# A change to a kernel

A Trainium2 kernel in Tile. Each change is traced through the code before it is run; then its result is given, and at the end why.

## The inputs

From the reference program:

~~~python
D_MODEL = 1024
BATCH = 1
SEQ = 256
DEPTH = 2
HEAD_DIM = 64
EPS = 1e-6
SWA_Q_HEADS = 8
SWA_KV_HEADS = 2
SWA_GROUP = SWA_Q_HEADS // SWA_KV_HEADS
WINDOW = 128
BLOCK = 128
SWA_WIDTH = SWA_Q_HEADS * HEAD_DIM
KV_WIDTH = SWA_KV_HEADS * HEAD_DIM
SSM_WIDTH = D_MODEL // 2
SSM_GROUP_CH = 16
SSM_GROUPS = SSM_WIDTH // SSM_GROUP_CH
SSM_STATE = 64
DT_MIN = 0.001
DT_MAX = 0.1
EVEN_IN = SWA_WIDTH + 2 * KV_WIDTH + SSM_WIDTH
EVEN_MIX = SWA_WIDTH + SSM_WIDTH
SB_HEADS = D_MODEL // HEAD_DIM
SB_WIDTH = SB_HEADS * HEAD_DIM
SB_BLOCK = 128
D_FF = -(-8 * D_MODEL // (3 * 256)) * 256
N_EVEN = (DEPTH + 1) // 2
N_ODD = DEPTH // 2
DEPTH_2 = 1
M_HEADS = 4
M_HEAD_DIM = 128
M_WIDTH = M_HEADS * M_HEAD_DIM
CONV_W = 4
CHUNK = 128
A_HEADS = 8
A_HEAD_DIM = 64
A_WIDTH = A_HEADS * A_HEAD_DIM
DIL_PATTERNS = ((128, 1), (512, 4), (2048, 16))
N_BUCKETS = 32
MAX_DISTANCE = 2048
MIX_WIDTH = M_WIDTH + A_WIDTH
IN_COLS = 3 * M_WIDTH + 2 * M_HEADS + 3 * A_WIDTH
PEER_HEADS = 8
def setup_inputs(seed=0):
    out = dict(first_inputs(seed))
    for name, value in second_inputs(seed + 1).items():
        if name != "x":
            out[name + "_2"] = value
    return out
def setup_inputs(seed=0):
    import zlib
    import numpy as np
    out = dict(_drawn_inputs(seed))
    spreads = {}
    factors = {'even_norm': 7.186,
     'q_norm': 8.0,
     'k_norm': 8.0,
     'sinks': 4.777,
     'ssm_a_re': 8.0,
     'ssm_b_re': 3.072,
     'ssm_b_im': 3.118,
     'ssm_c_re': 3.052,
     'ssm_c_im': 3.043,
     'ssm_b_glu': 8.0,
     'odd_norm': 4.078,
     'norm1_g_2': 4.67,
     'conv_b_2': 6.433,
     'ig_b_2': 200.0,
     'mh_norm_g_2': 8.0,
     'skip_m_2': 8.0,
     'qn_g_2': 8.0,
     'kn_g_2': 8.0,
     'norm2_g_2': 8.0,
     'w_query_2': 5.814,
     'sub_keys1_2': 5.986,
     'sub_keys2_2': 5.9,
     'expert_u_2': 6.449,
     'expert_v_2': 5.792}
    for name, (base, spread) in spreads.items():
        noise = np.random.default_rng([zlib.crc32(name.encode()), seed]).standard_normal(out[name].shape)
        drawn = base * np.exp(spread * noise) if base else spread * noise
        out[name] = __import__('jax').numpy.asarray(drawn.astype(out[name].dtype))
    for name, factor in factors.items():
        out[name] = (out[name] * factor).astype(out[name].dtype)
    return out
~~~

## The kernel

This version passes the check below. Parts that the changes do not touch are left out, as marked.

~~~python
import math
from contextlib import ExitStack
import numpy as np
import concourse.bass as bass
import concourse.tile as tile
from concourse import mybir
from concourse._compat import with_exitstack
F32 = mybir.dt.float32
F32R = mybir.dt.float32r
BF16 = mybir.dt.bfloat16
I32 = mybir.dt.int32
U32 = mybir.dt.uint32
AF = mybir.ActivationFunctionType
OP = mybir.AluOpType
AX = mybir.AxisListType
PSUM = bass.MemoryType.PSUM
DRAM = bass.MemoryType.DRAM
NEG = -1.0e30
# ... lines 19 to 40 left out
LC = 4
GAINS = ("even_norm", "ffn0", "odd_norm", "ffn1", "norm1", "norm2")
# ... lines 43 to 45 left out
def tile_kernel(ctx: ExitStack, tc: tile.TileContext, x, w, eu, ev, pp, cst, rows, ifb, wif, bias, wqk, subk, out, stage=99, dbg=None):
# ... lines 47 to 49 left out
    V = nc.vector
    G = nc.gpsimd
    T = nc.tensor
    S = nc.sync
    def act(o, i, f, **k):
        return A.activation(o, i, f, **k)
    def cp(o, i):
        return A.activation(o, i, AF.Copy)
    def tt(o, a, b, op, e=None):
        return (e or V).tensor_tensor(o, a, b, op=op)
    def mul(o, a, b, e=None):
        return tt(o, a, b, OP.mult, e)
    def add(o, a, b, e=None):
        return tt(o, a, b, OP.add, e)
    def sub(o, a, b, e=None):
        return tt(o, a, b, OP.subtract, e)
    def ts(o, a, s1, s2, op0, op1=None, e=None):
        if op1 is None:
            return (e or V).tensor_scalar(o, a, s1, None, op0=op0)
        return (e or V).tensor_scalar(o, a, s1, s2, op0=op0, op1=op1)
    def stt(o, a, s, b, op0, op1, **k):
        return V.scalar_tensor_tensor(o, a, s, b, op0=op0, op1=op1, **k)
    consts = ctx.enter_context(tc.tile_pool(name="consts", bufs=1))
    acts = ctx.enter_context(tc.tile_pool(name="acts", bufs=1))
    ring = ctx.enter_context(tc.tile_pool(name="ring", bufs=1))
    dram = ctx.enter_context(tc.tile_pool(name="dram", bufs=1, space=DRAM))
    psum = ctx.enter_context(tc.tile_pool(name="psum", bufs=1, space=PSUM))
    def bank(name="mm", bufs=4):
        return psum.tile([128, 512], F32, name=name, tag=name, bufs=bufs)
    class Stream:
# ... lines 80 to 83 left out
        def prefetch(self):
            self.ahead.append(self.load())
        def next(self):
            return self.ahead.pop(0) if self.ahead else self.load()
        def load(self):
            r = self.pool.tile([128, 1024], F32, name="raw", tag="raw", bufs=self.nraw)
            S.dma_start(r, self.ap[self.i])
            self.i += 1
            hi = ring.tile([128, 1024], F32R, name="whi", tag="whi", bufs=self.nh)
            lo = ring.tile([128, 1024], F32R, name="wlo", tag="wlo", bufs=self.nh)
# ... lines 94 to 96 left out
    def split(hi, lo, src, eng_hi="a"):
        if eng_hi == "a":
            cp(hi, src)
        else:
            V.tensor_copy(hi, src)
        sub(lo, src, hi.bitcast(F32))
# ... lines 103 to 105 left out
    wk = p1.enter_context(tc.tile_pool(name="wk", bufs=1))
# ... lines 107 to 123 left out
    ident = C("ident")
    def row_b(n, pool=None, q=None):
        a, b = RR[n]
        t = pool.tile([128, b - a], F32, name="row_" + n)
        (q or A).dma_start(t, bass.AP(tensor=rows.tensor, offset=rows.offset + a, ap=[[0, 128], [1, b - a]]))
        return t
    W = Stream(w, ring, 4, "w", 3)
# ... lines 131 to 138 left out
        V.tensor_copy(bfp(0), C("ident"))
# ... lines 140 to 142 left out
    def rsqrt(y, v, n, nm, pool=wk, e=G):
        u = pool.tile([128, n], F32, name=nm + "u", tag="rs_u%d" % n, bufs=2)
        ts(y.bitcast(I32), v.bitcast(I32), -0.5, float(0x5F3759DF), OP.mult, OP.add, e)
        for _ in range(3):
# ... lines 147 to 151 left out
    def transpose4(srcs, tag="mm"):
        p = bank(tag)
        for i, s_ in enumerate(srcs):
            T.transpose(p[:, i * 128:(i + 1) * 128], s_, ident)
        return p
    def prep(gain, acc=None):
        gi = GAINS.index(gain)
        ss = wk.tile([128, 4], F32, name="nss", tag="nss", bufs=2)
        pb = [bank() for _ in range(4)]
# ... lines 161 to 175 left out
        for j in range(2):
            for hf in range(2):
                sq = wk.tile([128, 512], F32, name="nsq", tag="nsq", bufs=1)
# ... lines 179 to 196 left out
    def mm_ws(p, hi, lo, off, kn, rh, rl, stride=128):
        seq = ((hi, rh), (lo, rh), (hi, rl))
        for a, (l, r) in enumerate(seq):
            for k in range(kn):
                T.matmul(p, l[:, off + k * stride:off + k * stride + 128], r[:, k, :],
                         start=(a == 0 and k == 0), stop=(a == 2 and k == kn - 1))
    def mm_xs(p, xhi, xlo, hi, lo, first, last):
        T.matmul(p, xhi, hi, start=first, stop=False)
        T.matmul(p, xlo, hi, start=False, stop=False)
        T.matmul(p, xhi, lo, start=False, stop=last)
    def xs_block(n=512, tag="mm"):
        ps = [bank(tag), bank(tag)]
        per = 1024 // n
        for u in range(8 // per):
            hi, lo = W.next()
# ... lines 212 to 218 left out
    def out_accum():
        return [[bank("acc", 4) for _ in range(2)] for _ in range(2)]
    def out_chunk(acc, oh, ol, first, last):
        out_chunks(acc, [(oh, ol)], first, last)
    def out_chunks(acc, os, first, last):
        ws = [W.next() for _ in os]
        for j in range(2):
            sl = slice(j * 128, (j + 1) * 128)
            for i, (oh, ol) in enumerate(os):
                hi, lo = ws[i]
                for hf in range(2):
                    c = slice(hf * 512, (hf + 1) * 512)
                    mm_xs(acc[j][hf], oh[:, sl], ol[:, sl], hi[:, c], lo[:, c], first and i == 0, last and i == len(os) - 1)
    def dump(n, ap):
        if n in dbg:
            S.dma_start(dbg[n], ap)
    def even_layer(_):
        es = ExitStack()
        sb = es.enter_context(tc.tile_pool(name="sb", bufs=1))
        at = st = sb
        ppb = st.tile([128, 1024], F32, name="ppb", tag="ppb")
        dbt = sb.tile([128, 8], F32, name="dbt")
        hmask = sb.tile([128, 2], F32, name="hmask")
        u4 = sb.tile([128, 16, 4, 64], F32, name="u4")
        G.memset(u4[:, :, 0:3, :], 0.0)
        bcd = [st.tile([128, 16, LC, 2, 16], F32, name="bcd%d" % i, tag="bcd%d" % i) for i in range(2)]
        for i in range(2):
            G.memset(bcd[i], 0.0)
        clr = sb.tile([128, 2, 16, LC, 2, 16], F32, name="clr")
        G.memset(clr, 0.0)
# ... lines 249 to 252 left out
        def exp_f32(o, x_):
# ... lines 254 to 257 left out
            ts(ni, r_, 1.0 / math.log(2.0), None, OP.mult)
            V.tensor_copy(nf, ni)
            stt(r_, nf, -0.693359375, r_, OP.mult, OP.add)
            stt(r_, nf, 0.693359375 - math.log(2.0), r_, OP.mult, OP.add)
            ts(sc_, nf, 8388608.0, 127.0 * 8388608.0, OP.mult, OP.add)
            ts(q_, r_, 1.0 / math.factorial(9), None, OP.mult)
            for i_ in range(8, 0, -1):
                stt(q_, q_, 1.0 / math.factorial(i_), r_, OP.add, OP.mult)
            stt(o, q_, 1.0, sc_.bitcast(F32), OP.add, OP.mult)
# ... lines 267 to 272 left out
        kf, rr, tmp = t16("kf"), t16("rr"), t16("tmp")
        ts(ki, ai, 1.0 / (2 * math.pi), None, OP.mult)
# ... lines 275 to 277 left out
        stt(rr, kf, -C1, ai, OP.mult, OP.add)
        stt(rr, kf, -C2, rr, OP.mult, OP.add)
        stt(rr, kf, -C3, rr, OP.mult, OP.add)
        ts(tmp, rr, math.pi, -2 * math.pi, OP.is_gt, OP.mult)
        add(rr, rr, tmp)
        ts(tmp, rr, -math.pi, 2 * math.pi, OP.is_lt, OP.mult)
        add(rr, rr, tmp)
        ts(rr, rr, 3.1415925, -3.1415925, OP.min, OP.max)
        sn, sh, cs = t16("sn"), t16("sh"), t16("cs")
        act(sn, rr, AF.Sin)
        act(sh, rr, AF.Sin, scale=0.5)
        mul(sh, sh, sh)
        ts(cs, sh, -2.0, 1.0, OP.mult, OP.add)
        def cmul(orr, oii, ar_, ai_, br_, bi_, shape, e=None):
            n_ = int(np.prod(shape[1:]))
            if e is G:
                b_ = st.tile([128, 4, 512], F32, name="cmG", tag="cmG")
                t = [b_[:, k, 0:n_] for k in range(4)]
            else:
                t = [st.tile([128, 1024], F32, name="cmV", tag="oq%d" % k)[:, 0:n_] for k in range(4)]
            if len(shape) == 3:
                t = [t_.rearrange("p (s q) -> p s q", s=shape[1]) for t_ in t]
# ... lines 300 to 304 left out
            sub(orr, t1, t2, e)
# ... lines 306 to 308 left out
        pr = st.tile([128, 16, LC + 1], F32, name="pr")
        pi = st.tile([128, 16, LC + 1], F32, name="pi")
# ... lines 311 to 314 left out
        for n in (1, 2):
            b3 = lambda t: t[:, :, n:n + 1].to_broadcast([128, 16, n])
            cmul(pr[:, :, n + 1:2 * n + 1], pi[:, :, n + 1:2 * n + 1], pr[:, :, 1:n + 1], pi[:, :, 1:n + 1],
                 b3(pr), b3(pi), [128, 16, n])
        lm1, den, wr, wi, t0, t1 = (t16(n) for n in ("lm1", "den", "wr", "wi", "t0", "t1"))
# ... lines 320 to 322 left out
        mul(t1, a_im, a_im)
        add(den, t0, t1)
        V.reciprocal(den, den)
        mul(t0, lm1, a_re)
        mul(t1, lim, a_im)
        add(t0, t0, t1)
        mul(wr, t0, den)
        t2, t3 = t16("t2"), t16("t3")
        mul(t2, lim, a_re)
        mul(t3, lm1, a_im)
        sub(t2, t2, t3)
        mul(wi, t2, den)
        W.prefetch()
        r = prep("even_norm")
        uP = sb.tile([128, 4, LC, 64], F32, name="uP")
        tc_ = lambda t: t.rearrange("p (c t) -> p t c", t=LC)
        pu = []
        for m in range(4):
            hi, lo = W.next()
            p = bank()
            mm_ws(p[:, :256], hi, lo, 0, 8, xh, xl)
            pu.append(p)
            if m == 0:
                continue
            if m == 1:
                rb = rows_of(r)
            for i in ((0, 1) if m == 1 else (m,)):
                mul(uP[:, i], tc_(pu[i][:, :256]), tc_(rb))
            if m == 1:
                S.dma_start(ppb, pp[:, PP["b_re"][0]:PP["c_im"][1]])
                S.dma_start(dbt, pp[:, PP["d"][0]:PP["bglu"][1]])
                S.dma_start(hmask, cst[:, CC["hmask"][0]:CC["hmask"][1]])
        dump("u", uP)
        ud = dram.tile([512, 256], F32, name="ud")
        S.dma_start(ud.rearrange("(m q) t -> q m t", m=4), uP.rearrange("q m t c -> q m (t c)"))
        uds = ud.rearrange("(s q) t -> q s t", q=32)
        for d_ in range(LC):
            (S if d_ % 2 else A).dma_start(u4[d_ * 32:(d_ + 1) * 32, :, d_:LC].rearrange("q s t c -> q s (t c)"),
                                           uds[:, :, 0:256 - 64 * d_])
        with tc.issue_after(last_dg[0].ins):
            ec = sb.tile([128, 16, 64], F32, name="ec")
            es_ = sb.tile([128, 16, 64], F32, name="es")
            zr, zi = cs, sn
            for n in range(2):
                nr, ni = t16("zr%d" % n), t16("zi%d" % n)
                cmul(nr, ni, zr, zi, zr, zi, [128, 16], G)
                zr, zi = nr, ni
            G.memset(ec[:, :, 0:1], 1.0)
            G.memset(es_[:, :, 0:1], 0.0)
            n = 1
            while n < 64:
                bz = lambda t: t[:, :, None].to_broadcast([128, 16, n])
                cmul(ec[:, :, n:2 * n], es_[:, :, n:2 * n], ec[:, :, 0:n], es_[:, :, 0:n], bz(zr), bz(zi), [128, 16, n], G)
                if n < 32:
                    nr, ni = t16("zr%d" % (10 + n)), t16("zi%d" % (10 + n))
                    cmul(nr, ni, zr, zi, zr, zi, [128, 16], G)
                    zr, zi = nr, ni
                n *= 2
# ... lines 381 to 389 stand in the diff
        bc = lambda t: t[:, :, None].to_broadcast([128, 16, 16])
        cmul(bbr, bbi, bc(wr), bc(wi), b_re, b_im, [128, 16, 16])
        cneg = st.tile([128, 16, 16], F32, name="cneg")
        ts(cneg, c_im, -1.0, None, OP.mult)
        def outer(outs, j0, terms, tags, e):
            bj = lambda t: t[:, :, j0:j0 + LC, None].to_broadcast([128, 16, LC, 16])
            bm = lambda t: t[:, :, None, :].to_broadcast([128, 16, LC, 16])
            for i, (p1_, m1_, p2_, m2_, op) in enumerate(terms):
                if tags is None:
                    b_ = st.tile([128, 2, 16, LC, 16], F32, name="cmG", tag="cmG")
                    q1, q2 = b_[:, 0], b_[:, 1]
                else:
                    q1, q2 = (st.tile([128, 16, LC, 16], F32, name="oq%d" % k, tag="oq%d" % (tags[i] + k)) for k in range(2))
                mul(q1, bj(p1_), bm(m1_), e)
                mul(q2, bj(p2_), bm(m2_), e)
                for h in range(2):
                    hs = slice(h * 64, (h + 1) * 64)
                    tt(outs[i][hs, :, :, h, :], q1[hs], q2[hs], op, e)
        outer(bcd, 0, ((pr, bbr, pi, bbi, OP.subtract), (pr, bbi, pi, bbr, OP.add)), (0, 2), V)
        outer([clr[:, i] for i in range(2)], 1, ((pr, c_re, pi, cneg, OP.add), (pr, cneg, pi, c_re, OP.subtract)), None, G)
# ... lines 410 to 511 stand in the diff
        return nxt
    def norm_heads(rq, ssv, ssq, r, n, pool, e):
        rbc = lambda t: t[:, :, None].to_broadcast([128, 2, n // 2])
        r2 = pool.tile([128, 2], F32, name="r2")
        mul(r2, r, r, e)
        s3 = ssv.rearrange("p (a b) -> p a b", a=2)
        mul(s3, ssq, rbc(r2), e)
        ts(ssv, ssv, 1.0 / 64, EPS, OP.mult, OP.add, e)
        rsqrt(rq, ssv, n, "q", pool, e)
# ... lines 521 to 588 stand in the diff
            pt = wk.tile([128, 8, 128], F32, name="pt", tag="nxn", bufs=2)
            for q in range(2):
                p = transpose4([sc[:, 4 * q + k, i * 128:(i + 1) * 128] for k in range(4)], tag)
                cp(pt[:, 4 * q:4 * q + 4], p.rearrange("p (h t) -> p h t", h=4))
            for h in range(8):
                T.matmul(po[:, h * 64:(h + 1) * 64], pt[:, h], v_t[:, i, kvof(h), :], start=(i == 0 and h == 0),
                         stop=(i == j), skip_group_check=True)
        o = sb.tile([128, 8, 64], F32, name="oatt", tag="oatt", bufs=2)
        mul(o, po.rearrange("p (h d) -> p h d", d=64), rd[:, :, None].to_broadcast([128, 8, 64]))
        p = transpose4([o[:, 2 * i:2 * i + 2].rearrange("p a b -> p (a b)") for i in range(4)], tag)
        split(oh[:, :, j * 128:(j + 1) * 128], ol[:, :, j * 128:(j + 1) * 128], p.rearrange("p (c t) -> p c t", c=4))
    def dil_attention(sb, qT, kT, v_t, oh, ol, bias_t, mult_t):
        for j in range(2):
            n = 128 * (j + 1)
            sc = sb.tile([128, 8, 256], F32, name="sc", tag="sc", bufs=1)
            for i in range(4):
                for a in range(2):
                    p = bank("acc", 4)
                    r = slice(a * 64, (a + 1) * 64)
                    T.matmul(p[:, :n], qT[r, i, j * 128:(j + 1) * 128], kT[r, i, :n], start=True, stop=True)
                    stt(sc[:, 2 * i + a, :n], p[:, :n], 0.125, bias_t[:, 2 * i + a, 256 - n:], OP.mult, OP.add)
            nm = sb.tile([128, 8], F32, name="nm", tag="nm", bufs=2)
            V.tensor_reduce(nm, sc[:, :, :n], axis=AX.X, op=OP.max, negate=True)
            den = sb.tile([128, 8], F32, name="den8", tag="den8", bufs=2)
            for h in range(8):
                act(sc[:, h, :n], sc[:, h, :n], AF.Exp, bias=nm[:, h:h + 1])
            mul(sc[:, :, :n], sc[:, :, :n], mult_t[:, None, 256 - n:].to_broadcast([128, 8, n]))
            V.tensor_reduce(den, sc[:, :, :n], axis=AX.X, op=OP.add)
            rd = sb.tile([128, 8], F32, name="rd", tag="rd", bufs=2)
            V.reciprocal(rd, den)
            attn_out(sb, j, sc, v_t, lambda h: h, rd, oh, ol, "acc")
    last_act = [None]
    def use_set(name):
        with tc.issue_after(last_act[0].ins):
            A.preload_act_table_set(name)
    def ffn(r, gain):
        es = ExitStack()
        sb = es.enter_context(tc.tile_pool(name="ff", bufs=1))
        acc = out_accum()
        pend = []
        for f in range(22):
            gh, gl = W.next()
            pg = bank()
            mm_ws(pg[:, :256], gh, gl, 0, 8, xh, xl)
            uh, ul = W.next()
            pu = bank()
            mm_ws(pu[:, :256], uh, ul, 0, 8, xh, xl)
            if f == 0:
                rb = rows_of(r)
            g_ = sb.tile([128, 256], F32, name="fg", tag="fg", bufs=2)
            mul(g_, pg[:, :256], rb)
            u_ = sb.tile([128, 256], F32, name="fu", tag="fu", bufs=2)
            mul(u_, pu[:, :256], rb)
            sg = sb.tile([128, 256], F32, name="fsg", tag="fsg", bufs=2)
            last_act[0] = act(sg, g_, AF.Silu)
            h = sb.tile([128, 256], F32, name="fh", tag="fh", bufs=2)
            mul(h, u_, sg)
            hh = sb.tile([128, 256], F32R, name="fhh", tag="fhh", bufs=4)
            hl = sb.tile([128, 256], F32R, name="fhl", tag="fhl", bufs=4)
            split(hh, hl, h)
            pend.append((hh, hl))
            if 1 <= f < 20:
                out_chunks(acc, [pend.pop(0)], f == 1, False)
        out_chunks(acc, pend, False, True)
        W.prefetch()
        nxt = prep(gain, acc)
        es.close()
        return nxt
    def odd_layer(r):
        es = ExitStack()
        sb = es.enter_context(tc.tile_pool(name="sbk", bufs=1))
        use_set("natural_log_exp_and_others")
        negtri, negone = load_c("negtri", sb), load_c("negone", sb)
        v_t = sb.tile([128, 2, 1024], F32, name="ov")
        for blk in range(2):
            ps = xs_block(512)
            for j in range(2):
                act(v_t[:, j, blk * 512:(blk + 1) * 512], ps[j], AF.Copy, scale=r[:, j:j + 1])
        rb = rows_of(r)
        acc = out_accum()
        pend = None
        for c in range(9):
            if c < 8:
                hi, lo = W.next()
                p = bank()
                mm_ws(p[:, :256], hi, lo, 0, 8, xh, xl)
                kT = sb.tile([128, 256], F32, name="okT", tag="okT", bufs=2)
                mul(kT, p[:, :256], rb)
                hi, lo = W.next()
                p = bank()
                mm_ws(p[:, :256], hi, lo, 0, 8, xh, xl)
                qT = sb.tile([128, 256], F32, name="oqT", tag="oqT", bufs=2)
                stt(qT, p[:, :256], 0.125, rb, OP.mult, OP.mult)
                ws = []
                for a in range(2):
                    r = slice(a * 64, (a + 1) * 64)
                    z = bank()
                    T.matmul(z[:, 0:256], kT[r, 0:128], qT[r, 0:256], start=True, stop=False, skip_group_check=True)
                    T.matmul(z[:, 256:384], kT[r, 128:256], qT[r, 128:256], start=False, stop=False, skip_group_check=True)
# ... lines 688 to 690 left out
                    act(e, e, AF.Exp, scale=-1.0)
                    act(e, e, AF.Ln, bias=1.0)
                    spl = sb.tile([128, 384], F32, name="ospl", tag="ospl", bufs=3)
                    stt(spl, zz, 0.0, e, OP.max, OP.add)
                    for o_ in (0, 256):
                        G.affine_select(spl[:, o_:o_ + 128], spl[:, o_:o_ + 128], pattern=[[1, 128]], compare_op=OP.is_gt,
                                        fill=0.0, base=0, channel_multiplier=-1)
                    T.matmul(zz, negtri, spl, start=False, stop=False, skip_group_check=True)
                    T.matmul(z[:, 128:256], negone, spl[:, 256:384], start=False, stop=False, skip_group_check=True)
                    for o_ in (0, 256):
                        T.matmul(z[:, o_:o_ + 128], bfp(0), bfp(1), start=False, stop=o_ == 256, skip_group_check=True)
                    wt = sb.tile([128, 384], F32, name="owt", tag="owt", bufs=4)
                    act(wt, zz, AF.Exp)
                    ws.append(wt)
                cur = ws
            if pend is not None:
                cc = c - 1
                po = bank()
                for a in range(2):
                    hc = slice((2 * cc + a) * 64, (2 * cc + a + 1) * 64)
                    o_ = po[a * 64:(a + 1) * 64]
                    T.matmul(o_[:, 0:256], v_t[:, 0, hc], pend[a][:, 0:256], start=True, stop=False, skip_group_check=True)
                    T.matmul(o_[:, 128:256], v_t[:, 1, hc], pend[a][:, 256:384], start=False, stop=True, skip_group_check=True)
                oh = sb.tile([128, 256], F32R, name="ooh", tag="ooh", bufs=2)
                ol = sb.tile([128, 256], F32R, name="ool", tag="ool", bufs=2)
                split(oh, ol, po[:, 0:256])
                out_chunk(acc, oh, ol, cc == 0, cc == 7)
            pend = cur if c < 8 else None
        W.prefetch()
        nxt = prep("ffn1", acc)
        es.close()
        return nxt
    def norm2():
        r = prep("norm2")
        rb = rows_of(r)
        for k in range(8):
            f = wk.tile([128, 256], F32, name="n2", tag="nxn", bufs=2)
            add(f, xh[:, k].bitcast(F32), xl[:, k].bitcast(F32))
            mul(f, f, rb)
            split(xh[:, k], xl[:, k], f)
    def mix2(r):
        es = ExitStack()
        sb = es.enter_context(tc.tile_pool(name="m2", bufs=1))
        exp4, reset = load_c("exp4", sb, 4), load_c("reset", sb, 4)
        cvt = sb.tile([128, 20], F32, name="cvt")
        S.dma_start(cvt, pp[:, PP["cw"][0]:PP["cb"][1]])
# ... lines 737 to 742 left out
        for m in range(4):
            hi, lo = W.next()
# ... lines 745 to 778 left out
        act(ab, ab, AF.Exp, scale=-1.0)
        act(ab, ab, AF.Ln, bias=1.0)
        stt(ls, fg, 0.0, ab, OP.min, OP.subtract)
        V.tensor_tensor_scan(bcum, reset, ls, 0.0, op0=OP.mult, op1=OP.add)
# ... lines 783 to 795 left out
        act(em, em, AF.Exp, scale=-1.0)
        act(iw, rM[:, 128:256], AF.Exp, scale=-1.0, bias=m1)
        act(w0, ra[:, 0:128], AF.Exp, bias=negM[:, 127:128])
        pc = bank()
        for i, s_ in enumerate((ra[:, 0:128], ra[:, 128:256], em[:, 0:128], em[:, 128:256], iw, w0)):
# ... lines 801 to 803 left out
        qT = sb.tile([128, 4, 256], F32, name="mqT")
        kT = sb.tile([128, 4, 256], F32, name="mkT")
# ... lines 806 to 819 left out
        da = das.enter_context(tc.tile_pool(name="da", bufs=1))
        bias_t = da.tile([128, 8, 256], F32, name="bias_t")
        S.dma_start(bias_t, bias)
        qn_g, kn_g = (row_b(n, da, S) for n in ("qn", "kn"))
        gqk = qn_g
        mul(gqk, qn_g, kn_g)
        qp = xs_block(512, "acc")
        kp = xs_block(512, "acc")
        ssq = da.tile([128, 2, 16], F32, name="ssq2")
        for j in range(2):
            sq = da.tile([128, 16, 64], F32, name="sq2", tag="sq2", bufs=1)
# ... lines 831 to 833 left out
        rq = da.tile([128, 32], F32, name="rq2")
        ssv = da.tile([128, 32], F32, name="ssv2")
        rq3 = norm_heads(rq, ssv, ssq, r, 32, da, V)
        aqT = da.tile([128, 4, 256], F32, name="aqT")
        akT = da.tile([128, 4, 256], F32, name="akT")
        for j in range(2):
            for which, ps, dst in ((0, qp, aqT), (1, kp, akT)):
                qn = da.tile([128, 8, 64], F32, name="qn2", tag="qn2", bufs=2)
# ... lines 842 to 876 left out
        for c in range(2):
            t0 = slice(c * 128, (c + 1) * 128)
            p = bank()
            for h in range(4):
                T.matmul(p[:, h * 128:(h + 1) * 128], exp4[:, h * 128:(h + 1) * 128], negM[:, t0], start=h == 0, stop=False,
                         skip_group_check=True)
# ... lines 883 to 936 left out
        acc = out_accum()
# ... lines 938 to 954 left out
        W.i = 216
        steps = []
    elif only is not None:
        W.i = W_START[only]
# ... lines 959 to 980 left out
    p2 = ctx.enter_context(tc.tile_pool(name="p2", bufs=1))
# ... lines 982 to 994 left out
    def q_step(m):
        hi, lo = W.next()
        p = bank()
        mm_ws(p[:, :256], hi, lo, 0, 8, xh, xl)
        qT = p2.tile([128, 256], F32, name="pqT", tag="cand", bufs=2)
# ... lines 1000 to 1003 left out
        sc = scs[:, m * 256:(m + 1) * 256].rearrange("p (j k) -> p j k", j=2)
# ... lines 1005 to 1035 left out
        V.tensor_reduce(gs, gt, axis=AX.X, op=OP.add)
# ... lines 1037 to 1050 left out
    def top_d(j, i, h):
        d_ = st_j[j]
        oh = p2.tile([128, 16, 16], F32, name="toh", tag="cand", bufs=2)
# ... lines 1054 to 1056 left out
    def top_e(j):
# ... lines 1058 to 1060 left out
        for i, s_ in enumerate((f(d_["e12"][:, 0]), f(d_["e12"][:, 1]), f(d_["gt"]))):
            T.transpose(p[:, i * 128:(i + 1) * 128], s_, ident)
        js = slice(j * 128, (j + 1) * 128)
# ... lines 1064 to 1070 left out
    def u_step(e):
        hi, lo = UW.next()
# ... lines 1073 to 1104 left out
        bg.append((2.4, lambda m=m: top_a(m)))
# ... lines 1106 to 1108 left out
        bg.append((0.2, lambda j=j: top_b0(j)))
        bg += [(2.0, lambda j=j, h=h: top_b(j, h)) for h in range(8)]
        bg.append((1.0, lambda j=j: top_c(j)))
        bg += [(1.0, lambda j=j, i=i, h=h: top_d(j, i, h)) for i in range(2) for h in range(8)]
        bg.append((0.3, lambda j=j: top_e(j)))
    UW = Stream(eu, ring, 4, "u", 3)
# ... lines 1115 to 1127 left out
    VW = Stream(ev, ring, 4, "u", 3)
    acc = out_accum()
# ... lines 1130 to 1132 left out
    for e in range(128):
        hi, lo = VW.next()
# ... lines 1135 to 1150 left out
def _xs(Wm, n=512):
    K, N = Wm.shape
    per = 1024 // n
# ... lines 1154 to 1187 left out
def pack(I):
    I = {k: np.asarray(v) for k, v in I.items()}
# ... lines 1190 to 1206 left out
    oq, ok, ov = _ws(od[:, :1024]), _ws(od[:, 1024:2048]), _xs(od[:, 2048:])
# ... lines 1208 to 1250 left out
    bias = np.where(ok_[:, None], I["rel_bias_2"][_bucket(d)].transpose(0, 2, 1), np.float32(NEG)).astype(np.float32)
# ... lines 1252 to 1256 left out
def kernel(**inputs):
# ... lines 1258 to 1262 left out
    for name in ORDER:
        a = packed[name]
        arrays[f"in_{name}_dram"] = a
        args.append(nc.dram_tensor(f"in_{name}_dram", a.shape, mybir.dt.from_np(a.dtype), kind="ExternalInput").ap())
# ... lines 1267 to 1271 left out
~~~

## The check

Each version is built for the chip and then run in the instruction-level simulator with its race detector on. The run must end, and the outputs must be finite and agree with the reference within bounds. A version can fail by a data race, a semaphore race, a deadlock, NaN or inf, wrong values, a read of memory that it has not written, or a refusal by the build. The simulator fills memory that was never written with NaN and refuses most reads of bytes that still belong to an earlier tile. Tile gives a tile its slot at its first write; tiles of one tag take their slots in the order in which the code first writes them, while other ready work may be reordered; a deadlock over slots is found when the kernel is built.

## Change 1, to the kernel above

~~~diff
--- before.py
+++ after.py
@@ -381,9 +381,9 @@
         qp = xs_block(512, "acc")
         kvp = xs_block(256, "acc")
         late_consts()
-        oh = at.tile([128, 4, 256], F32R, name="oh")
-        ol = at.tile([128, 4, 256], F32R, name="ol")
-        sw = swa_inputs(at, qp, kvp, r)
+        row_small = lambda n: row_b(n, sb, S)
+        qn_g, kn_g, sk = row_small("q_norm"), row_small("k_norm"), row_small("sinks")
+        mul(kn_g, qn_g, kn_g)
         b_re, b_im, c_re, c_im = (ppb[:, i * 256:(i + 1) * 256].rearrange("p (s q) -> p s q", s=16) for i in range(4))
         bbt = st.tile([128, 2, 16, 16], F32, name="bbt", tag="bbt")
         bbr, bbi = bbt[:, 0], bbt[:, 1]
@@ -410,102 +410,8 @@
         rho_t = sb.tile([128, 16, 64], F32, name="rho_t")
         cp(rho_t, rho[:, :, None].to_broadcast([128, 16, 64]))
         G.memset(rho_t[:, :, 0:1], 0.0)
-        bct = [[sb.tile([128, 8, 128], F32, name="bct%d%d" % (i, q), tag="oq%d" % (2 * i + q)) for q in range(2)]
-               for i in range(2)]
-        for q in range(4):
-            for i in range(2):
-                p = transpose4([bcd[i][:, 4 * q + k].rearrange("p j h q -> p (j h q)") for k in range(4)])
-                cp(bct[i][q // 2][:, 4 * (q % 2):4 * (q % 2) + 4, :], p.rearrange("p (s n) -> p s n", s=4))
-        f2 = lambda t: t.rearrange("p s c -> p (s c)")
-        hms = []
-        for half in range(2):
-            sr = slice(half * 8, half * 8 + 8)
-            sp = [bank(), bank()]
-            for s8 in range(8):
-                for i in range(2):
-                    T.matmul(sp[i][:, s8 * 64:(s8 + 1) * 64], bct[i][half][:, s8], u4[:, half * 8 + s8, LC - 1],
-                             start=True, stop=True)
-            ecf, esf, rhf = f2(ec[:, sr]), f2(es_[:, sr]), f2(rho_t[:, sr])
-            hm = sb.tile([128, 2, 8, 64], F32, name="hm", tag="oq%d" % half)
-            hms.append(hm)
-            V.memset(hm[:, :, :, 0:1], 0.0)
-            g_ = [wk.tile([128, 2, 512], F32, name="g", tag="nxn", bufs=2) for _ in range(2)]
-            g1, g2, g3, g4 = g_[0][:, 0], g_[0][:, 1], g_[1][:, 0], g_[1][:, 1]
-            mul(g1, sp[0], ecf)
-            mul(g2, sp[1], esf)
-            add(g1, g1, g2)
-            mul(g3, sp[1], ecf)
-            mul(g4, sp[0], esf)
-            sub(g3, g3, g4)
-            gr, gi = g2, g4
-            V.tensor_tensor_scan(gr, rhf, g1, 0.0, op0=OP.mult, op1=OP.add)
-            V.tensor_tensor_scan(gi, rhf, g3, 0.0, op0=OP.mult, op1=OP.add)
-            for i, (a_, b_, o_) in enumerate(((ecf, esf, OP.subtract), (esf, ecf, OP.add))):
-                mul(g1, gr, a_)
-                mul(g3, gi, b_)
-                v8 = lambda t: t.rearrange("p (s c) -> p s c", s=8)[:, :, 0:63]
-                tt(hm[:, i, :, 1:64], v8(g1), v8(g3), o_)
-        swa_sinks(at, *sw, oh, ol, (0,))
-        kt = sb.tile([128, 16, 32], F32, name="kt", tag="bbt")
-        p = bank()
-        for s_ in range(16):
-            for i in range(2):
-                T.matmul(p[:, s_ * 16:(s_ + 1) * 16], bcd[i][:, s_].rearrange("p j h q -> p (j h q)"),
-                         (c_re, cneg)[i][:, s_], start=i == 0, stop=i == 1)
-        mul(kt.rearrange("p s (h q) -> p s h q", h=2), p[:, 0:256].rearrange("p (s q) -> p s q", s=16)[:, :, None, :].to_broadcast([128, 16, 2, 16]),
-            hmask[:, None, :, None].to_broadcast([128, 16, 2, 16]))
-        swa_sinks(at, *sw, oh, ol, (1,))
-        yc = sb.tile([128, 16, 64], F32, name="yc", tag="cmG")
-        yT = sb.tile([128, 4, 256], F32, name="yT", tag="qT")
-        yg = sb.tile([128, 4, 256], F32, name="yg", tag="bcd0")
-        yhl = sb.tile([128, 2, 4, 256], F32R, name="yhl", tag="bcd1")
-        yh, yl = yhl[:, 0], yhl[:, 1]
-        yb = [bank(), bank()]
-        for mp in range(2):
-            for m in (2 * mp, 2 * mp + 1):
-                for q in range(4):
-                    T.matmul(yb[mp][q * 32:(q + 1) * 32, (m % 2) * 256:(m % 2 + 1) * 256], kt[:, 4 * m + q],
-                             u4[:, 4 * m + q].rearrange("p t c -> p (t c)"), start=m % 2 == 0, stop=False, skip_group_check=True)
-        for mp in range(2):
-            sr = slice(mp * 8, mp * 8 + 8)
-            m2 = slice(mp * 2, mp * 2 + 2)
-            p = bank()
-            for s8 in range(8):
-                s_ = mp * 8 + s8
-                for i in range(2):
-                    T.matmul(p[:, s8 * 64:(s8 + 1) * 64], clr[:, i, s_].rearrange("p j h q -> p (j h q)"), hms[mp][:, i, s8],
-                             start=i == 0, stop=i == 1)
-            cp(yc[:, sr], p.rearrange("p (s c) -> p s c", s=8))
-            y4 = yb[mp].rearrange("p (m t c) -> p m t c", m=2, t=LC)
-            for q in range(4):
-                for t_ in range(LC):
-                    T.matmul(y4[q * 32:(q + 1) * 32, :, t_], ident[:, t_ * 32:(t_ + 1) * 32], yc[:, mp * 8 + q:mp * 8 + 8:4],
-                             start=False, stop=t_ == LC - 1, skip_group_check=True)
-            for m in range(2 * mp, 2 * mp + 2):
-                stt(yT[:, m], uP[:, m].rearrange("p t c -> p (t c)"), dbt[:, m:m + 1], yb[mp][:, (m % 2) * 256:(m % 2 + 1) * 256],
-                    OP.mult, OP.add)
-            act(yg[:, m2], yT[:, m2], AF.Gelu_apprx_tanh)
-            split(yh[:, m2], yl[:, m2], yg[:, m2])
-        acc = out_accum()
-        out_chunks(acc, [(oh[:, k], ol[:, k]) for k in range(2)], True, False)
-        out_chunks(acc, [(oh[:, k], ol[:, k]) for k in range(2, 4)], False, False)
-        os_ = sb.tile([128, 4, 256], F32, name="os", tag="oq0")
-        soh = sb.tile([128, 4, 256], F32R, name="soh", tag="oq1")
-        sol = sb.tile([128, 4, 256], F32R, name="sol", tag="oq2")
-        sg4 = sb.tile([128, 4, 256], F32, name="sg", tag="oq3")
-        for m in range(4):
-            if m % 2 == 0:
-                hi, lo = W.next()
-            p = bank()
-            mm_ws(p[:, :256], hi, lo, (m % 2) * 512, 4, yh, yl)
-            sg = sg4[:, m]
-            act(sg, p[:, :256], AF.Sigmoid, bias=dbt[:, 4 + m:5 + m])
-            mul(os_[:, m].rearrange("p (c t) -> p t c", t=LC), yg[:, m].rearrange("p (t c) -> p t c", t=LC),
-                sg.rearrange("p (t c) -> p t c", t=LC))
-            split(soh[:, m], sol[:, m], os_[:, m])
-        dump("os", os_)
-        out_chunk(acc, soh[:, 0], sol[:, 0], False, False)
-        out_chunks(acc, [(soh[:, k], sol[:, k]) for k in range(1, 4)], False, True)
+        with tc.manual_schedule(engines={mybir.EngineType.PE, mybir.EngineType.DVE, mybir.EngineType.Activation}):
+            acc = even_core(sb, r, qp, kvp, kn_g, sk, bcd, bbt, c_re, cneg, clr, u4, uP, ec, es_, rho_t, hmask, dbt)
         W.prefetch()
         nxt = prep("ffn0", acc)
         es.close()
@@ -521,68 +427,280 @@
         rq3 = rq.rearrange("p (a b) -> p a b", a=2)
         mul(rq3, rq3, rbc(r), e)
         return rq3
-    def swa_inputs(at, qp, kvp, r):
-        row_small = lambda n: row_b(n, at, S)
-        qn_g, kn_g, sk = row_small("q_norm"), row_small("k_norm"), row_small("sinks")
-        mul(kn_g, qn_g, kn_g)
-        ssq = at.tile([128, 2, 10], F32, name="ssq")
-        v_t = at.tile([128, 2, 2, 64], F32, name="v_t")
-        for j in range(2):
-            sq = at.tile([128, 10, 64], F32, name="sq", tag="sc", bufs=1)
-            act(sq[:, 0:8], qp[j].rearrange("p (h d) -> p h d", d=64), AF.Square)
-            act(sq[:, 8:10], kvp[j][:, 0:128].rearrange("p (h d) -> p h d", d=64), AF.Square)
-            act(v_t[:, j], kvp[j][:, 128:256].rearrange("p (a d) -> p a d", a=2), AF.Copy, scale=r[:, j:j + 1])
+    def even_core(sb, r, qp, kvp, kn_g, sk, bcd, bbt, c_re, cneg, clr, u4, uP, ec, es_, rho_t, hmask, dbt):
+        H8 = lambda t: t.rearrange("p (h d) -> p h d", d=64)
+        oh = sb.tile([128, 4, 256], F32R, name="oh")
+        ol = sb.tile([128, 4, 256], F32R, name="ol")
+        ssq = sb.tile([128, 2, 10], F32, name="ssq")
+        v_t = sb.tile([128, 2, 2, 64], F32, name="v_t")
+        rq = sb.tile([128, 20], F32, name="rq")
+        ssv = sb.tile([128, 20], F32, name="ssv")
+        qT = sb.tile([128, 4, 256], F32, name="qT", tag="qT")
+        kT = sb.tile([128, 256], F32, name="kT")
+        at = [{}, {}]
+        def squares(j):
+            sq = sb.tile([128, 10, 64], F32, name="sq", tag="sc", bufs=1)
+            act(sq[:, 0:8], H8(qp[j]), AF.Square)
+            act(sq[:, 8:10], H8(kvp[j][:, 0:128]), AF.Square)
+            act(v_t[:, j], H8(kvp[j][:, 128:256]), AF.Copy, scale=r[:, j:j + 1])
             V.tensor_reduce(ssq[:, j], sq, axis=AX.X, op=OP.add)
-        rq = at.tile([128, 20], F32, name="rq")
-        ssv = at.tile([128, 20], F32, name="ssv")
-        rq3 = norm_heads(rq, ssv, ssq, r, 20, at, V)
-        qT = at.tile([128, 4, 256], F32, name="qT", tag="qT")
-        kT = at.tile([128, 256], F32, name="kT")
-        for j in range(2):
+        def heads(j, rq3):
+            qn = sb.tile([128, 8, 64], F32, name="qn", tag="oatt", bufs=2)
+            mul(qn, H8(qp[j]), rq3[:, j, 0:8, None].to_broadcast([128, 8, 64]))
+            kn = sb.tile([128, 2, 64], F32, name="kn", tag="kn", bufs=2)
+            mul(kn, H8(kvp[j][:, 0:128]), rq3[:, j, 8:10, None].to_broadcast([128, 2, 64]))
+            mul(kn, kn, kn_g[:, None, :].to_broadcast([128, 2, 64]))
+            at[j].update(qn=qn, kn=kn)
+        def heads_T(j):
             js = slice(j * 128, (j + 1) * 128)
-            qn = at.tile([128, 8, 64], F32, name="qn", tag="oatt", bufs=2)
-            mul(qn, qp[j].rearrange("p (h d) -> p h d", d=64), rq3[:, j, 0:8, None].to_broadcast([128, 8, 64]))
-            kn = at.tile([128, 2, 64], F32, name="kn", tag="kn", bufs=2)
-            mul(kn, kvp[j][:, 0:128].rearrange("p (h d) -> p h d", d=64), rq3[:, j, 8:10, None].to_broadcast([128, 2, 64]))
-            mul(kn, kn, kn_g[:, None, :].to_broadcast([128, 2, 64]))
-            p = transpose4([qn[:, 2 * i:2 * i + 2].rearrange("p a b -> p (a b)") for i in range(4)])
+            qn, kn = at[j]["qn"], at[j]["kn"]
+            p = transpose4([qn[:, 2 * i:2 * i + 2].rearrange("p a b -> p (a b)") for i in range(4)], "acc")
             act(qT[:, :, js], p.rearrange("p (c t) -> p c t", c=4), AF.Copy, scale=0.125)
-            p = bank()
+            p = bank("acc")
             T.transpose(p[:, :128], kn.rearrange("p a b -> p (a b)"), ident)
             cp(kT[:, js], p[:, :128])
-        return qT, kT, v_t, sk
-    def swa_sinks(at, qT, kT, v_t, sk, oh, ol, js_):
-        for j in js_:
+        def scores(j):
             n = 128 * (j + 1)
             js = slice(j * 128, (j + 1) * 128)
-            pb = [bank("acc", 4) for _ in range(4)]
-            mx = at.tile([128, 4, 2], F32, name="mx", tag="mx", bufs=2)
-            for b in range(2):
-                for a in range(2):
-                    p = pb[2 * b + a]
-                    r = slice(a * 64, (a + 1) * 64)
-                    for i in range(2):
+            nb = 2 * (j + 1)
+            per = 8 // nb
+            pb = [bank("acc") for _ in range(nb)]
+            for b in range(nb // 2):
+                for a_ in range(2):
+                    p = pb[2 * b + a_]
+                    rr = slice(a_ * 64, (a_ + 1) * 64)
+                    for i in range(per):
                         o = p[:, i * n:(i + 1) * n]
-                        T.matmul(o, qT[r, 2 * b + i, js], kT[r, :n], start=i == 0, stop=False, skip_group_check=True)
+                        T.matmul(o, qT[rr, per * b + i, js], kT[rr, :n], start=i == 0, stop=False, skip_group_check=True)
                         T.matmul(o, bfp(0), swab[:, 256 - n:], start=False, stop=True, skip_group_check=True)
-                    V.tensor_reduce(mx[:, 2 * b:2 * b + 2, a], p[:, 0:2 * n].rearrange("p (i s) -> p i s", i=2), axis=AX.X, op=OP.max)
+            at[j].update(pb=pb, n=n, per=per)
+        def smax(j):
+            n, per, pb = at[j]["n"], at[j]["per"], at[j]["pb"]
+            mx = sb.tile([128, 4, 2], F32, name="mx", tag="mx", bufs=2)
+            for k, p in enumerate(pb):
+                b, a_ = k // 2, k % 2
+                V.tensor_reduce(mx[:, per * b:per * b + per, a_], p[:, 0:per * n].rearrange("p (i s) -> p i s", i=per), axis=AX.X,
+                                op=OP.max)
             mx = mx.rearrange("p i a -> p (i a)")
             tt(mx, mx, sk, OP.max)
-            nm = at.tile([128, 8], F32, name="nm", tag="nm", bufs=2)
+            nm = sb.tile([128, 8], F32, name="nm", tag="nm", bufs=2)
             ts(nm, mx, -1.0, None, OP.mult)
-            den = at.tile([128, 8], F32, name="den8", tag="den8", bufs=2)
-            sc = at.tile([128, 8, 256], F32, name="sc", tag="sc", bufs=1)
+            e8 = sb.tile([128, 8], F32, name="e8", tag="e8", bufs=2)
+            add(e8, sk, nm)
+            at[j].update(nm=nm, e8=e8)
+        def exps(j):
+            n, per, pb, nm, e8 = (at[j][k] for k in ("n", "per", "pb", "nm", "e8"))
+            den = sb.tile([128, 8], F32, name="den8", tag="den8", bufs=2)
+            sc = sb.tile([128, 8, 256], F32, name="sc", tag="sc", bufs=1)
             for h in range(8):
-                i, a = h // 2, h % 2
-                act(sc[:, h, :n], pb[2 * (i // 2) + a][:, (i % 2) * n:(i % 2 + 1) * n], AF.Exp, bias=nm[:, h:h + 1],
+                i, a_ = h // 2, h % 2
+                act(sc[:, h, :n], pb[2 * (i // per) + a_][:, (i % per) * n:(i % per + 1) * n], AF.Exp, bias=nm[:, h:h + 1],
                     accum_out=den[:, h:h + 1])
-            e8 = at.tile([128, 8], F32, name="e8", tag="e8", bufs=2)
-            add(e8, sk, nm)
             act(e8, e8, AF.Exp)
+            at[j].update(den=den, sc=sc)
+        def recip(j):
+            den, e8 = at[j]["den"], at[j]["e8"]
             add(den, den, e8)
-            rd = at.tile([128, 8], F32, name="rd", tag="rd", bufs=2)
+            rd = sb.tile([128, 8], F32, name="rd", tag="rd", bufs=2)
             V.reciprocal(rd, den)
-            attn_out(at, j, sc, v_t, lambda h: h % 2, rd, oh, ol, "acc")
+            at[j]["rd"] = rd
+        def probs_T(j, i):
+            pt = sb.tile([128, 8, 128], F32, name="pt", tag="oq%d" % (2 + i))
+            for q in range(2):
+                p = transpose4([at[j]["sc"][:, 4 * q + k, i * 128:(i + 1) * 128] for k in range(4)], "acc")
+                cp(pt[:, 4 * q:4 * q + 4], p.rearrange("p (h t) -> p h t", h=4))
+            at[j]["pt%d" % i] = pt
+        def values(j, i):
+            if i == 0:
+                at[j]["po"] = bank("acc")
+            for h in range(8):
+                T.matmul(at[j]["po"][:, h * 64:(h + 1) * 64], at[j]["pt%d" % i][:, h], v_t[:, i, h % 2, :],
+                         start=(i == 0 and h == 0), stop=(i == j), skip_group_check=True)
+        def scaled(j):
+            o = sb.tile([128, 8, 64], F32, name="oatt", tag="oatt", bufs=2)
+            mul(o, H8(at[j]["po"]), at[j]["rd"][:, :, None].to_broadcast([128, 8, 64]))
+            at[j]["o"] = o
+        def out_T(j):
+            at[j]["pT"] = transpose4([at[j]["o"][:, 2 * i:2 * i + 2].rearrange("p a b -> p (a b)") for i in range(4)], "acc")
+        def out_split(j):
+            js = slice(j * 128, (j + 1) * 128)
+            split(oh[:, :, js], ol[:, :, js], at[j]["pT"].rearrange("p (c t) -> p c t", c=4))
+        bct = [[sb.tile([128, 8, 128], F32, name="bct%d%d" % (i, q), tag="oq%d" % (2 * i + q)) for q in range(2)]
+               for i in range(2)]
+        def inputs_T(q):
+            for i in range(2):
+                p = transpose4([bcd[i][:, 4 * q + k].rearrange("p j h q -> p (j h q)") for k in range(4)])
+                cp(bct[i][q // 2][:, 4 * (q % 2):4 * (q % 2) + 4, :], p.rearrange("p (s n) -> p s n", s=4))
+        sp = [None, None]
+        def states(half):
+            sp[half] = [bank(), bank()]
+            for s8 in range(8):
+                for i in range(2):
+                    T.matmul(sp[half][i][:, s8 * 64:(s8 + 1) * 64], bct[i][half][:, s8], u4[:, half * 8 + s8, LC - 1],
+                             start=True, stop=True)
+        kt = sb.tile([128, 16, 32], F32, name="kt", tag="bbt")
+        pk = [None]
+        def taps(ss):
+            if pk[0] is None:
+                pk[0] = bank()
+            for s_ in ss:
+                for i in range(2):
+                    T.matmul(pk[0][:, s_ * 16:(s_ + 1) * 16], bcd[i][:, s_].rearrange("p j h q -> p (j h q)"),
+                             (c_re, cneg)[i][:, s_], start=i == 0, stop=i == 1)
+        def taps_out():
+            mul(kt.rearrange("p s (h q) -> p s h q", h=2),
+                pk[0][:, 0:256].rearrange("p (s q) -> p s q", s=16)[:, :, None, :].to_broadcast([128, 16, 2, 16]),
+                hmask[:, None, :, None].to_broadcast([128, 16, 2, 16]))
+        f2 = lambda t: t.rearrange("p s c -> p (s c)")
+        hms = [None, None]
+        def scan_ops(half):
+            sr = slice(half * 8, half * 8 + 8)
+            ecf, esf, rhf = f2(ec[:, sr]), f2(es_[:, sr]), f2(rho_t[:, sr])
+            hm = sb.tile([128, 2, 8, 64], F32, name="hm", tag="oq%d" % half)
+            hms[half] = hm
+            g_ = [wk.tile([128, 2, 512], F32, name="g", tag="nxn", bufs=2) for _ in range(2)]
+            g1, g2, g3, g4 = g_[0][:, 0], g_[0][:, 1], g_[1][:, 0], g_[1][:, 1]
+            v8 = lambda t: t.rearrange("p (s c) -> p s c", s=8)[:, :, 0:63]
+            s0, s1 = sp[half]
+            return [
+                lambda: mul(g1, s0, ecf),
+                lambda: mul(g2, s1, esf),
+                lambda: mul(g3, s1, ecf),
+                lambda: mul(g4, s0, esf),
+                lambda: add(g1, g1, g2),
+                lambda: sub(g3, g3, g4),
+                lambda: V.tensor_tensor_scan(g2, rhf, g1, 0.0, op0=OP.mult, op1=OP.add),
+                lambda: V.tensor_tensor_scan(g4, rhf, g3, 0.0, op0=OP.mult, op1=OP.add),
+                lambda: V.memset(hm[:, :, :, 0:1], 0.0),
+                lambda: mul(g1, g2, ecf),
+                lambda: mul(g3, g4, esf),
+                lambda: tt(hm[:, 0, :, 1:64], v8(g1), v8(g3), OP.subtract),
+                lambda: mul(g1, g2, esf),
+                lambda: mul(g3, g4, ecf),
+                lambda: tt(hm[:, 1, :, 1:64], v8(g1), v8(g3), OP.add),
+            ]
+        def run(ops):
+            for f in ops:
+                f()
+        yb = [None, None]
+        pc = [None, None]
+        yc = sb.tile([128, 16, 64], F32, name="yc", tag="cmG")
+        def own(mp):
+            yb[mp] = bank()
+            for m in (2 * mp, 2 * mp + 1):
+                for q in range(4):
+                    T.matmul(yb[mp][q * 32:(q + 1) * 32, (m % 2) * 256:(m % 2 + 1) * 256], kt[:, 4 * m + q],
+                             u4[:, 4 * m + q].rearrange("p t c -> p (t c)"), start=m % 2 == 0, stop=False, skip_group_check=True)
+        def carried(mp):
+            pc[mp] = bank()
+            for s8 in range(8):
+                s_ = mp * 8 + s8
+                for i in range(2):
+                    T.matmul(pc[mp][:, s8 * 64:(s8 + 1) * 64], clr[:, i, s_].rearrange("p j h q -> p (j h q)"),
+                             hms[mp][:, i, s8], start=i == 0, stop=i == 1)
+        def carried_out(mp):
+            cp(yc[:, mp * 8:mp * 8 + 8], pc[mp].rearrange("p (s c) -> p s c", s=8))
+        def carried_T(mp):
+            y4 = yb[mp].rearrange("p (m t c) -> p m t c", m=2, t=LC)
+            for q in range(4):
+                for t_ in range(LC):
+                    T.matmul(y4[q * 32:(q + 1) * 32, :, t_], ident[:, t_ * 32:(t_ + 1) * 32], yc[:, mp * 8 + q:mp * 8 + 8:4],
+                             start=False, stop=t_ == LC - 1, skip_group_check=True)
+        def skip(mp):
+            for m in range(2 * mp, 2 * mp + 2):
+                stt(yT[:, m], uP[:, m].rearrange("p t c -> p (t c)"), dbt[:, m:m + 1], yb[mp][:, (m % 2) * 256:(m % 2 + 1) * 256],
+                    OP.mult, OP.add)
+        def gelu(mp):
+            m2 = slice(mp * 2, mp * 2 + 2)
+            act(yg[:, m2], yT[:, m2], AF.Gelu_apprx_tanh)
+            split(yh[:, m2], yl[:, m2], yg[:, m2])
+        W.prefetch()
+        for q in range(4):
+            inputs_T(q)
+        squares(0)
+        squares(1)
+        rq3 = norm_heads(rq, ssv, ssq, r, 20, sb, V)
+        states(0)
+        states(1)
+        heads(0, rq3)
+        heads(1, rq3)
+        heads_T(0)
+        heads_T(1)
+        r0 = scan_ops(0)
+        run(r0[:6])
+        scores(0)
+        taps(range(8))
+        run(r0[6:8])
+        smax(0)
+        exps(0)
+        run(r0[8:])
+        r1 = scan_ops(1)
+        run(r1[:4])
+        probs_T(0, 0)
+        taps(range(8, 16))
+        recip(0)
+        values(0, 0)
+        run(r1[4:6])
+        scaled(0)
+        taps_out()
+        carried(0)
+        scores(1)
+        run(r1[6:8])
+        out_T(0)
+        out_split(0)
+        smax(1)
+        carried_out(0)
+        exps(1)
+        run(r1[8:])
+        own(0)
+        own(1)
+        carried_T(0)
+        recip(1)
+        probs_T(1, 0)
+        carried(1)
+        values(1, 0)
+        carried_out(1)
+        probs_T(1, 1)
+        carried_T(1)
+        values(1, 1)
+        yT = sb.tile([128, 4, 256], F32, name="yT", tag="qT")
+        yg = sb.tile([128, 4, 256], F32, name="yg", tag="bcd0")
+        yhl = sb.tile([128, 2, 4, 256], F32R, name="yhl", tag="bcd1")
+        yh, yl = yhl[:, 0], yhl[:, 1]
+        skip(0)
+        gelu(0)
+        scaled(1)
+        out_T(1)
+        skip(1)
+        out_split(1)
+        gelu(1)
+        acc = out_accum()
+        out_chunk(acc, oh[:, 0], ol[:, 0], True, False)
+        W.prefetch()
+        out_chunk(acc, oh[:, 1], ol[:, 1], False, False)
+        W.prefetch()
+        out_chunk(acc, oh[:, 2], ol[:, 2], False, False)
+        W.prefetch()
+        out_chunk(acc, oh[:, 3], ol[:, 3], False, False)
+        os_ = sb.tile([128, 4, 256], F32, name="os", tag="oq0")
+        soh = sb.tile([128, 4, 256], F32R, name="soh", tag="oq1")
+        sol = sb.tile([128, 4, 256], F32R, name="sol", tag="oq2")
+        sg4 = sb.tile([128, 4, 256], F32, name="sg", tag="oq3")
+        for m in range(4):
+            if m % 2 == 0:
+                hi, lo = W.next()
+                W.prefetch()
+            p = bank()
+            mm_ws(p[:, :256], hi, lo, (m % 2) * 512, 4, yh, yl)
+            sg = sg4[:, m]
+            act(sg, p[:, :256], AF.Sigmoid, bias=dbt[:, 4 + m:5 + m])
+            mul(os_[:, m].rearrange("p (c t) -> p t c", t=LC), yg[:, m].rearrange("p (t c) -> p t c", t=LC),
+                sg.rearrange("p (t c) -> p t c", t=LC))
+            split(soh[:, m], sol[:, m], os_[:, m])
+        dump("os", os_)
+        out_chunk(acc, soh[:, 0], sol[:, 0], False, False)
+        out_chunks(acc, [(soh[:, k], sol[:, k]) for k in range(1, 4)], False, True)
+        return acc
     def attn_out(sb, j, sc, v_t, kvof, rd, oh, ol, tag):
         po = bank(tag, 4)
         for i in range(j + 1):
~~~

### Trace

1. The diff in order.
 - Hunk 1: `swa_inputs` and the early `oh`/`ol` go; the `q_norm`, `k_norm` and `sinks` rows are loaded in the layer.
 - Hunk 2: the inline body becomes `even_core(...)` under `tc.manual_schedule` for PE, DVE and Activation.
 - Hunk 3: `even_core` is defined. It uses PSUM tags "mm" (4) and "acc" (4), and SBUF tags sc, oatt, oq0..3, nxn, bbt, cmG, qT, bcd0 and bcd1. `scores` now takes `nb = 2 * (j + 1)` banks. `pt` moves to oq2/oq3. Weight prefetches are added, and attention and SSM pieces are interleaved.

2. Row tiles. `mul(kn_g, qn_g, kn_g)` runs before `even_core`, and `kn_g` and `sk` are passed in. Both are written by the `row_b` DMAs before their reads, and the call matches all 18 parameters by position. `bbt` is unused inside. The names `c_re`, `cneg`, `ec`, `es_` and `rho_t` are written earlier in the layer. Closed.

3. Shapes in `scores`. At j=0: n=128, nb=2, per=4, so i runs 0..3 and the columns reach 512. The row group is `4*b + i` with b=0, giving 0..3. At j=1: n=256, nb=4, per=2, columns again 512, and `2*b + i` gives 0..3. In `exps`, at j=0 h=7: i=3, a_=1, bank index 1, columns 384:512. At j=1 h=7: bank 2*(3//2)+1 = 3, columns 256:512. The `smax` slices are `mx[:, 0:4, a_]` at j=0, then `0:2` and `2:4` at j=1. All indices agree with the writers. The `start=i == 0` flag clears written-bits for the whole bank over the written quadrants, and later groups overwrite at clear bits; the following mask matmul then adds. This is the rule that the Trainium skill's PSUM page gives for groups at disjoint columns.

4. Tag "mm", four banks. Each `inputs_T` tile is copied at once. `states(0)` and `states(1)` hold four. Does `taps(range(8))` find one? `run(r0[:6])` contains all four reads of `sp[0]`, so two are free. `run(r1[:4])` ends the reads of `sp[1]`. `carried(0)` takes one and `carried_out(0)` reads it. `own(0)`, `own(1)` and `carried(1)` then hold three. Never more than four are live, and each release stands before the need. Closed.

5. SBUF tags.
 - `sc` (1 slot): sq(0), sq(1), sc(0), sc(1). The last reader of sc(0) is `probs_T(0, 0)`, before `exps(1)`.
 - oq0/oq1: `hm` follows `bct[0][half]`, which `states(half)` read.
 - oq2/oq3: `pt` follows `bct[1][*]`, read by `states`; the second oq2 `pt` is written after `values(0, 0)`.
 - nxn (2 slots): the tiles of `scan_ops(1)` are first written at `run(r1[:4])`, after `run(r0[8:])`.
 - `kt` in bbt: first written at `taps_out`, after the `outer` reads of bbr/bbi.
 - bcd0/bcd1: `yg` and `yhl` are written after both `taps` calls.
 - qT: `yT` is first written in `skip(0)`, after `scores(1)`.
 - oatt (2 slots): qn(0), qn(1), then o(0), o(1); `heads_T` reads the qn tiles earlier.
 All of these close in written order.

6. Tag "acc", four banks, in written order.
 - qp[0], qp[1], kvp[0] and kvp[1] hold four. `squares` and `heads` read them, and `heads(1)` precedes `heads_T(0)`: free.
 - `heads_T(0)` and `heads_T(1)` take two each, each copied by Activation.
 - `scores(0)` takes two; `smax(0)` and `exps(0)` read them before `probs_T(0, 0)`, whose two are copied at once.
 - `values(0, 0)` takes one (po), and `scaled(0)` reads it: zero live.
 - `scores(1)` takes `nb = 4` banks: four live.

7. What follows `scores(1)`? The lines are `run(r1[6:8])`, `out_T(0)`, `out_split(0)`, `smax(1)`, `carried_out(0)`, `exps(1)`. `out_T(0)` calls `transpose4(..., "acc")`, so it first writes a fifth acc tile. Does any of the four free up earlier? Readers of `pb` of j=1 are only `smax(1)` (DVE) and `exps(1)` (Activation), both written after `out_T(0)`. `run(r1[6:8])` is two scans on wk tiles and touches no acc bank. No slot is free when PE reaches `out_T(0)`.

8. Can `exps(1)` run ahead anyway? The region names PE, DVE and Activation in `manual_schedule`, so these engines keep written order. On Activation, `out_split(0)` begins with `cp(hi, src)`, which reads `at[0]["pT"]`, the product of `out_T(0)`. `exps(1)` stands behind that copy. On DVE, `sub(lo, src, ...)` of the same split also reads pT and stands before `smax(1)`, whose `nm` is the bias of `exps(1)`. The ring is: `out_T(0)` needs a bank of `pb`; the bank needs `exps(1)` and `smax(1)`; those stand behind the split; the split needs `out_T(0)`. It contains no timing. The Trainium skill's overview of engines states strict FIFO for ScalarE and VectorE, so the hardware queues offer no escape either.

9. Is the count of four real? `bank(name="mm", bufs=4)` with "acc" gives four slots, and "mm" holds the other four of eight PSUM banks. In the old code `swa_sinks` ran its reduces and exponentials before `attn_out` took its next acc bank, so no such ring existed there.

10. Remaining places. `scores(1)` aside, `out_T(1)` comes after `exps(1)` and `scaled(1)`, and `out_accum` comes after `out_split(1)`, so acc has room. The stream has one block ahead before `out_chunk` 0, and each pop is followed by at most one prefetch. The three-block `out_chunks` at the end asks for three whi/wlo slots of `nh`, as in the stream's arguments `4, "w", 3`; the constructor is left out, and the old call took the same three. Nothing here fails earlier.

11. Weighing. Shapes, operands and SBUF tags close. The acc bank ring of steps 7 and 8 is met on every schedule that respects the written order, and it arises when slots are given out, before any simulation of values. No earlier fault appears. The forecast is a deadlock over PSUM slots, found when the kernel is built.

Verdict before the run: it deadlocks (chance of passing: 4 in 100).

### Result

The version deadlocked.

~~~text
DeadlockException: Deadlock detected!
Tile raw_1311 (needed by I-1312, InstDMACopy from kernel.py::90) is waiting for a slot of tag 'raw' (without tag= or offset=, a tile's tag is its name) of pool 'ring' (bufs=4); all of that tag's slots are held by raw_1247, raw_1265, raw_1283, raw_1305.
Tile acc_1059 (needed by I-1060, InstMatmult from kernel.py::155) is waiting for a slot of tag 'acc' (without tag= or offset=, a tile's tag is its name) of pool 'psum' (bufs=4); all of that tag's slots are held by acc_1037, acc_1038, acc_1039, acc_1040.
If the tiles on a line above must be live at the same time, raise bufs= for their tag or give some of them another tag.
  line 1386, in kernel: with tile.TileContext(nc) as tc:
~~~

## Trying a fix

Steps 6 to 8 found this. acc_1037 to acc_1040 are the four `pb` banks of `scores(1)`; acc_1059 is the `out_T(0)` bank. The raw line is its wake: likely the splits of raw_1247 to raw_1305 wait behind the same ring, so raw_1311 gets no slot.

~~~diff
--- before.py
+++ after.py
@@ -645,8 +645,8 @@
         taps_out()
         carried(0)
+        out_T(0)
+        out_split(0)
         scores(1)
         run(r1[6:8])
-        out_T(0)
-        out_split(0)
         smax(1)
         carried_out(0)
~~~

`scaled(0)` leaves no acc bank live, so `out_T(0)` takes one and `out_split(0)` frees it before `scores(1)` takes four. The next acc bank is asked for by `probs_T(1, 0)`, after `smax(1)` and `exps(1)`. The tag "mm" and the SBUF tags keep their order. Raw blocks should then drain through their splits. The remaining risk is a hidden fault in the later prefetches or in left-out lines of the stream; it seems small. Chance of passing: 84 in 100.

The patched version passed the check.

The run confirms that the printed move ends the stall; that the raw line was only its wake rests on left-out lines, though it too is gone. The patch cures the fault, untried on a chip. It gives up some overlap: on PE `scores(1)` now stands behind `out_T(0)`, and its fourth bank behind `out_split(0)`. The same two calls placed after `exps(1)` would also break the ring, untested.

## Why change 1 failed

The deciding rule is that a slot is taken at first write and freed only after its last reader: the first half is in the stated check, the second fits the message. That the `tc.manual_schedule` region keeps written order is inferred from its name and the result.

On a chip. The build stops while the instructions are being ordered, so no program exists and nothing reaches a chip.

The trace in hindsight. The forecast was right, and steps 6, 7 and 8 decided it. The patched version bears them out: with the transpose and split ahead of `scores(1)`, and the later prefetches unchanged, the build completes and the values agree.

Step 8 names the wrong page for strict FIFO of ScalarE and VectorE: the Trainium skill states it on its TensorE and PSUM pages. Hardware queues also play no part in an ordering made at build time.

Step 8 rested on a guess as well, that `manual_schedule` keeps written order, which the results support. The trace did not foresee the message's raw line; step 10 left the stream's constructor open. No second fault showed.

To carry over. When a change interleaves two pipelines under a fixed engine order, count the live tiles of each tag, in PSUM and in SBUF, in written order. At each new first write that finds the tag full, check that all the remaining readers of some earlier holder can run without waiting for the new tile, either directly, through work that stands before them on their own engine, or through another engine.
